# A change to a kernel

A Trainium2 kernel in raw Bass. Each change is traced through the code before it is run; then its result is given, and at the end why.

## The inputs

From the reference program:

~~~python
D_MODEL = 2048
BATCH = 1
SEQ = 256
DEPTH = 1
DEC_BATCH = 8
DEC_SEQ = 1
PAST_LEN = 1024
PAGE_SIZE = 128
A_HEADS = 8
A_DH = 128
A_W = A_HEADS * A_DH
MOBA_BLOCK = 256
MOBA_TOPK = 3
MOBA_Q_CHUNK = 32
T5_BUCKETS = 32
T5_MAX_DIST = 128
R_HEADS = 4
R_DK = 256
R_DV = 256
R_KW = R_HEADS * R_DK
R_VW = R_HEADS * R_DV
RET_CHUNK = 128
RET_ROPE_BASE = 10000.0
M_HEADS = 4
M_DH = 256
M_W = M_HEADS * M_DH
N_MEM = 256
D_FF = 5632
EPS = 1e-6
NEG_INF = -1e30
IN_SECTIONS = (A_W, A_W, A_W, R_KW, R_KW, R_VW, R_VW, M_W)
SPLIT_POINTS = tuple(int(s) for s in np.cumsum(IN_SECTIONS)[:-1])
IN_COLS = int(sum(IN_SECTIONS))
kernel_name = "hybrid_moba_retention_memory_decoder_step"
_drawn_inputs = setup_inputs
def setup_inputs(seed: int = 0) -> dict:
    key = jax.random.key(seed)
    ks = iter(jax.random.split(key, 48))
    n_pages = PAST_LEN // PAGE_SIZE
    used = DEC_BATCH * n_pages
    n_pool = used + used // 4
    def nrm(shape, scale):
        return jax.random.normal(next(ks), shape, jnp.float32) * scale
    def gain(shape):
        return 1.0 + nrm(shape, 0.05)
    page_table = jax.random.permutation(next(ks), n_pool)[:used].reshape(DEC_BATCH, n_pages).astype(jnp.int32)
    return {
        "x_prompt": nrm((BATCH, SEQ, D_MODEL), 1.0),
        "x_sample": nrm((DEC_BATCH, DEC_SEQ, D_MODEL), 1.0),
        "mem_prompt": nrm((BATCH, N_MEM, D_MODEL), 1.0),
        "cache_k": nrm((DEPTH, n_pool, PAGE_SIZE, A_HEADS, A_DH), 1.0),
        "cache_v": nrm((DEPTH, n_pool, PAGE_SIZE, A_HEADS, A_DH), 1.0),
        "cache_mem_k": nrm((DEPTH, DEC_BATCH, N_MEM, M_HEADS, M_DH), 1.0),
        "cache_mem_v": nrm((DEPTH, DEC_BATCH, N_MEM, M_HEADS, M_DH), 1.0),
        "state_ret": nrm((DEPTH, DEC_BATCH, R_HEADS, R_DK, R_DV), 0.1),
        "page_table": page_table,
        "t5_table": nrm((T5_BUCKETS, A_HEADS), 0.5),
        "ffn1_norm": gain((DEPTH, D_MODEL)),
        "ffn1_w1": nrm((DEPTH, D_MODEL, D_FF), D_MODEL ** -0.5),
        "ffn1_w3": nrm((DEPTH, D_MODEL, D_FF), D_MODEL ** -0.5),
        "ffn1_w2": nrm((DEPTH, D_FF, D_MODEL), D_FF ** -0.5),
        "mix_norm": gain((DEPTH, D_MODEL)),
        "mem_norm": gain((DEPTH, D_MODEL)),
        "w_in": nrm((DEPTH, D_MODEL, IN_COLS), D_MODEL ** -0.5),
        "w_mem_kv": nrm((DEPTH, D_MODEL, 2 * M_W), D_MODEL ** -0.5),
        "w_gate": nrm((DEPTH, D_MODEL, 3 * D_MODEL), D_MODEL ** -0.5),
        "b_gate": nrm((DEPTH, 3 * D_MODEL), 0.1),
        "w_br_moba": nrm((DEPTH, A_W, D_MODEL), A_W ** -0.5),
        "w_br_ret": nrm((DEPTH, R_VW, D_MODEL), R_VW ** -0.5),
        "w_br_mem": nrm((DEPTH, M_W, D_MODEL), M_W ** -0.5),
        "w_out": nrm((DEPTH, D_MODEL, D_MODEL), D_MODEL ** -0.5),
        "ffn2_norm": gain((DEPTH, D_MODEL)),
        "ffn2_w1": nrm((DEPTH, D_MODEL, D_FF), D_MODEL ** -0.5),
        "ffn2_w3": nrm((DEPTH, D_MODEL, D_FF), D_MODEL ** -0.5),
        "ffn2_w2": nrm((DEPTH, D_FF, D_MODEL), D_FF ** -0.5),
        "final_norm": gain((D_MODEL,)),
    }
def setup_inputs(seed=0):
    import zlib
    import numpy as np
    out = dict(_drawn_inputs(seed))
    spreads = {}
    factors = {'b_gate': 4.43, 'ffn2_norm': 3.003}
    for name, (base, spread) in spreads.items():
        noise = np.random.default_rng([zlib.crc32(name.encode()), seed]).standard_normal(out[name].shape)
        drawn = base * np.exp(spread * noise) if base else spread * noise
        out[name] = jnp.asarray(drawn.astype(out[name].dtype))
    for name, factor in factors.items():
        out[name] = (out[name] * factor).astype(out[name].dtype)
    return out
~~~

## The kernel

This version passes the check below. Parts that the changes do not touch are left out, as marked.

~~~python
import numpy as np
import concourse.bass as bass
import concourse.mybir as mybir
F32 = mybir.dt.float32
F32R = mybir.dt.float32r
I32 = mybir.dt.int32
ALU = mybir.AluOpType
ACT = mybir.ActivationFunctionType
AX = mybir.AxisListType
P = 128
D_MODEL, SEQ, DEC, PAST, PAGE = 2048, 256, 8, 1024, 128
A_HEADS, A_DH, MOBA_BLOCK, MOBA_TOPK, T5_BUCKETS, T5_MAX_DIST = 8, 128, 256, 3, 32, 128
R_HEADS, R_DK, R_DV, ROPE_BASE = 4, 256, 256, 10000.0
M_HEADS, M_DH, N_MEM = 4, 256, 256
BR_W = 1024
D_FF, EPS, NEG_INF = 5632, 1e-6, -1e30
N = SEQ + DEC
KT = D_MODEL // P
BT = BR_W // P
UK, UC = 8, 256
NPAGES = PAST // PAGE
N_BLOCKS = PAST // MOBA_BLOCK
HID = 16
FFN_BLOCKS = [(0, 16), (16, 16), (32, 12)]
B_MEM = 0
B_FFN1 = B_MEM + 2
FFN_BODIES = sum(n // 4 + 2 for _, n in FFN_BLOCKS)
B_IN = B_FFN1 + FFN_BODIES
B_IN_R, B_IN_M, B_IN_A = B_IN, B_IN + 4, B_IN + 5
B_GATE = B_IN + 8
B_OUT = B_GATE + 12
# ... lines 32 to 34 left out
C_QA, C_QR, C_QM = 0, 3 * BR_W, 7 * BR_W
GAMMA = [1.0 - 2.0 ** (-5 - h) for h in range(R_HEADS)]
def t5_bucket(n):
    exact = T5_BUCKETS // 2
    nf = np.maximum(n, 1).astype(np.float32)
    large = exact + (np.log(nf / exact) / np.float32(np.log(T5_MAX_DIST / exact))
                     * (T5_BUCKETS - exact)).astype(np.int32)
    return np.where(n < exact, n, np.minimum(large, T5_BUCKETS - 1))
def constants():
    half = R_DK // 2
    inv = (1.0 / (np.float32(ROPE_BASE) ** np.linspace(0.0, 1.0, half, dtype=np.float32))).astype(np.float32)
    pos = np.concatenate([np.arange(SEQ), np.full(DEC, PAST)]).astype(np.float32)
# ... lines 47 to 54 left out
    eye = np.eye(T5_BUCKETS, dtype=np.float32)
    return {
# ... lines 57 to 61 left out
        "bucket_prompt": np.ascontiguousarray(eye[:, t5_bucket(SEQ - 1 - np.arange(SEQ))]),
        "bucket_decode": np.ascontiguousarray(eye[:, t5_bucket(PAST - np.arange(PAST))]),
    }
def build(nc, d, o, sem, PS, block):
    base = -(-nc.sbuf_base // 64) * 64
    def at(name, shape, offset, dt=F32):
        return nc.alloc_sbuf_tensor_at(name, [P, *shape], dt, offset=base + offset)
# ... lines 69 to 73 left out
    A_SPLIT = A_RAW + 4 * UK * UC * 4
    A_EV = A_SPLIT + 4 * UK * UC * 4
    A_SMALL = A_EV + 8 * ROWT
    A_MID = A_SMALL + 2656
# ... lines 78 to 85 left out
    EV = at("EV", [8, N], A_EV)
# ... lines 87 to 94 left out
    ones = small("ones", [P])
    gT = small("gT", [P])
    rinv = small("rinv", [N])
    bias0 = small("bias0", [A_HEADS])
# ... lines 99 to 102 left out
    ptab = at("ptab", [DEC * NPAGES], A_MID + 33536, I32)
# ... lines 104 to 111 left out
    junk = at("junk", [D_MODEL], A_EV)
# ... lines 113 to 118 left out
    grow = at("grow", [P], A_EV)
    mkT0 = at("mkT0", [BT, N_MEM], A_MID)
    mvT0 = at("mvT0", [BT, N_MEM], A_MID + 8192)
    mkTok = at("mkTok", [2, BR_W], A_MID + 16384)
    mvTok0 = at("mvTok0", [2, BR_W], A_MID + 24576)
# ... lines 124 to 131 left out
    vrTok = at("vrTok", [2, BR_W], A_MID + 4 * T8)
# ... lines 133 to 136 left out
    vrS = at("vrS", [BR_W], HB + 2 * ROWT + 64)
    st = at("st", [2, 2, R_DV], HB + 2 * ROWT + 64)
    krTok = at("krTok", [2, BR_W], HB + 2 * ROWT + 64 + 4096)
    vB = at("vB", [2, BR_W], HB + 2 * ROWT + 64 + 4096)
# ... lines 141 to 144 left out
    sqb = at("sqb", [2, 2, SEQ], A_EV)
    attb = at("attb", [2, 2, SEQ], A_EV + 4096)
# ... lines 147 to 151 left out
    vaTok = at("vaTok", [2, BR_W], A_MID + 3 * T8)
    rows = at("rows", [3, BR_W], A_X)
    kaTok = at("kaTok", [2, BR_W], A_EV)
# ... lines 155 to 157 left out
    biasD = at("biasD", [NPAGES, A_HEADS], A_MID + 4 * T8 + 512)
    kvA = at("kvA", [V_RING, BR_W], A_MID)
    qBA = at("qBA", [2, BR_W], A_MID + 16384)
    orow = at("orow", [2, 2, P], A_EV + 4 * ROWT)
    DEC_A = A_MID + 24576
    Sb = at("Sb", [2, NPAGES, A_HEADS], A_EV + 4 * ROWT)
    accT = at("accT", [KT, N], A_X)
    omH = at("omH", [BT, N], HB, F32R)
    omL = at("omL", [BT, N], HB + T8, F32R)
    qmT = at("qmT", [BT, N], A_MID)
    mkT = at("mkT", [BT, N_MEM], A_MID + T8)
    mvTok = at("mvTok", [2, BR_W], A_MID + T8 + 8192)
    qmS = at("qmS", [BR_W], A_MID + T8 + 16384)
    kvM = at("kvM", [4, BR_W], A_MID + T8 + 20480)
    qBM = at("qBM", [2, BR_W], A_X)
# ... lines 173 to 182 stand in the diff
        g = where + 2 * w
        for k, n in enumerate(("mp", "mx", "se", "rd", "om", "eo", "t", "x1")):
            t[n] = at(f"{kind}_{n}", [DEC, heads], g + k * DEC * heads * 4)
        g += 8 * DEC * heads * 4
        t["oS"] = at(f"{kind}_oS", [BT, DEC], g)
        t["o2"] = at(f"{kind}_o2", [BT, DEC], g + 256)
        if kind == "A":
            t["gate"] = at("A_gate", [DEC, N_BLOCKS, heads], g + 512)
            t["excl"] = at("A_excl", [DEC, N_BLOCKS, heads], g + 1536)
            t["cmp"] = at("A_cmp", [DEC, heads], g + 2560)
        return t
# ... lines 194 to 200 stand in the diff
    pair_free = [sem(f"pair_free{p}") for p in range(2)]
    up_scaled, down_scaled, hid_hi, hid_ready = map(sem, ("up_scaled", "down_scaled", "hid_hi", "hid_ready"))
    gr_scaled, gate_scaled, merge_step = map(sem, ("gr_scaled", "gate_scaled", "merge_step"))
    sq_ready, sq_used, ms_ready, sqrt_ready, h_hi, h_ready = map(sem, (
        "sq_ready", "sq_used", "ms_ready", "sqrt_ready", "h_hi", "h_ready"))
    gain_turned, gain_set, mem_turned, mem_hi, mem_lo = map(sem, (
        "gain_turned", "gain_set", "mem_turned", "mem_hi", "mem_lo"))
    tok_sq, tok_ms, tok_sqrt, tok_diag, tok_ps, tok_r = map(sem, (
        "tok_sq", "tok_ms", "tok_sqrt", "tok_diag", "tok_ps", "tok_r"))
    x_turned, x_copied, kv_turned, kv_out = map(sem, ("x_turned", "x_copied", "kv_turned", "kv_out"))
# ... lines 211 to 216 left out
    gain_in, ident_in, rot_in, decay_in, t5_in, pt_in = map(sem, (
        "gain_in", "ident_in", "rot_in", "decay_in", "t5_in", "pt_in"))
    ones_set, mk_in = sem("ones_set"), sem("mk_in")
    stored = sem("stored")
    kept = sem("kept")
    turned, turn_out = sem("turned"), sem("turn_out")
    att_ps, att_sb, o_ps, o_sq, ms_ps, r_done, kd_ready, s_ps, s_out = map(sem, (
        "att_ps", "att_sb", "o_ps", "o_sq", "ms_ps", "r_done", "kd_ready", "s_ps", "s_out"))
    r_var, r_sqrt = sem("r_var"), sem("r_sqrt")
    st_sent = [sem(f"st_sent{p}") for p in range(2)]
    s_in = [sem(f"s_in{p}") for p in range(4)]
    vb_in = [sem(f"vb_in{p}") for p in range(2)]
    s_scaled, s_new, s_back = sem("s_scaled"), sem("s_new"), [
        sem(f"s_back{p}") for p in range(4)]
# ... lines 231 to 237 stand in the diff
    q_in = [sem(f"q_in{s}") for s in range(2)]
    qb_in = [sem(f"qb_in{s}") for s in range(2)]
    kq_ready = sem("kq_ready")
    gate_ps, sum_ps, d_sb, d_exp, d_max, d_maxall, d_logit = map(sem, (
        "gate_ps", "sum_ps", "d_sb", "d_exp", "d_max", "d_maxall", "d_logit"))
    own_ready, r_all_done, samp_sq, samp_ms, samp_var, samp_sqrt, m_done, a_done = map(sem, (
        "own_ready", "r_all_done", "samp_sq", "samp_ms", "samp_var", "samp_sqrt", "m_done", "a_done"))
    d_prob = sem("d_prob")
# ... lines 246 to 312 left out
    def sp_wide(sp, B, W, col, steps=(0, 1)):
# ... lines 314 to 335 left out
    def sp_gate_unit(sp, r, i, c, u):
        sp_unit_free(sp, i + (B_GATE + 4 * r), c, u)
# ... lines 338 to 346 left out
    def sp_page_number(sp, i, c, g):
        return sp.value_load(ptab[0:1, bass.ds(i * 2 * NPAGES + (c * NPAGES + g), 1)],
# ... lines 349 to 351 left out
        sp.wait_ge(kv_used[s], i4 + (DKA.base // 4 + 2 * c + g // 4))
        sp.dma_start(kvA[:, s, :], d["cache_k"][bass.ds(page, 1), :, :].rearrange("a p c -> (a p) c")
                     ).then_inc(page_full[s], 16)
    def sp_value_page(sp, page, k, g):
        s, _, used = v_slot(k, g)
        if used > 1:
            sp.wait_ge(kv_used[s], used - 1)
        sp.dma_start(kvA[:, s, :], d["cache_v"][bass.ds(page, 1), :, :].rearrange("a p c -> (a p) c")
                     ).then_inc(page_full[s], 16)
# ... lines 361 to 367 stand in the diff
            for c in range(2):
                sp.wait_ge(kv_used[3], i4 + (DKA.base // 4 + 2 * c - 2))
                sp.dma_start(qBA[:, c, :], scratch["qa"][bass.ds(i * 2 + c, 1), :].to_broadcast(
                    [P, BR_W])).then_inc(q_in[c], 16)
                for u in range(4):
                    nr, ni, n_c = (0, i, 1) if c == 0 else (1, 0, 0) if isinstance(i, int) else (0, i + 1, 0)
                    sp_unit_free(sp, ni + (B_GATE + 4 * nr), n_c, u)
                    pages = [sp_page_number(sp, i, c, 2 * u + j) for j in range(2)]
                    sp_gate_load(sp, nr, ni, n_c, u)
# ... lines 377 to 386 left out
        for k in range(DEC):
            for u in range(4):
                ni, n_c = (k // 2, 1) if k % 2 == 0 else (k // 2 + 1, 0)
                sp_unit_free(sp, B_GATE + 4 + ni, n_c, u)
                sp_gate_load(sp, *((1, ni) if ni < 4 else (2, 0)), n_c, u)
                for v in (8 * k + 2 * u + 4, 8 * k + 2 * u + 5):
                    if v < DEC * NPAGES:
# ... lines 394 to 410 left out
    def dve_split(dve, B, c, u, nk=UK, gate=False):
# ... lines 412 to 415 left out
    def nothing(*_):
        pass
    def split_body(split, eng, B, evac, nks=(8, 8, 8, 8), last=False, between=nothing):
        on_dve = split is dve_split
# ... lines 420 to 454 left out
    def pe_pair_free(pe, B, c, u):
        wait_count(pe, pair_free[u // 2], 2 * B + c)
    def pe_drained(pe, B):
        pe.wait_ge(pair_free[0], 2 * B)
        pe.wait_ge(pair_free[1], 2 * B)
    def pe_wide(pe, B, rhs, n=N, nk=UK, need=nothing, between=nothing):
# ... lines 461 to 472 left out
    def pe_ffn(pe, B0, which, first, sums):
        B, steps = B0, which * FFN_UPS
        for blk, (_, n) in enumerate(FFN_BLOCKS):
            if blk == 0:
                pe_wide(pe, B, (hH, hL), need=pe_h_needed(pe, 2 * which), between=first)
            with pe.Fori(1 if blk == 0 else 0, n // 4) as i:
                pe_wide(pe, i + B, (hH, hL))
            B += n // 4
            def hid_needed(slot):
                if slot < 2:
                    pe.wait_ge(hid_ready, steps + n // 4 * (slot + 1))
            if blk < 2:
                pe_wide(pe, B, (hidH, hidL), nk=n // 2, need=hid_needed)
                pe_wide(pe, B + 1, (hidH, hidL), nk=n // 2)
            else:
                pe_wide(pe, B, (hidH, hidL), nk=n // 2, need=hid_needed, between=lambda slot: sums(slot))
                pe_wide(pe, B + 1, (hidH, hidL), nk=n // 2, between=lambda slot: sums(8 + slot))
            B += 2
            steps += n // 2
    def pe_sums(pe, q, p):
        pe.wait_ge(sq_ready, 8 * q + p + 1)
        for k in range(2):
            last = nc.tensor.matmul(PS[:, 4, 0:N], ones[:, :], EV[:, 2 * (p % 4) + k, :],
                                    start=p == 0 and k == 0, stop=p == 7 and k == 1)
        last.then_inc(sq_used, 1)
    def pe_sums_between(pe, q):
        def between(slot):
            if slot % 2 and slot >= 3:
                pe_sums(pe, q, slot // 2 - 1)
        return between
    def pe_last_sum(pe, q):
        def between(slot):
            if slot == 0:
                pe_sums(pe, q, 7)
        return between
    def pe_gates(pe, r):
        def body(i):
            for c in range(2):
                B = i + (B_GATE + 4 * r)
# ... lines 512 to 537 left out
    def v_slot(k, g):
        v = NPAGES * k + g
        keys_full, keys_used = (DEC * NPAGES // 4, DKA.base // 4 + DEC * NPAGES // 4) if v % V_RING < 4 else (0, 0)
        return v % V_RING, 16 * (keys_full + v // V_RING + 1), keys_used + v // V_RING + 1
    def pe_value_page(pe, k, g):
        s, full, _ = v_slot(k, g)
        pe.wait_ge(page_full[s], full)
        for j in range(4):
            last = nc.tensor.matmul(PS[32 * j:32 * j + A_HEADS, row_bank(PAST_ROWS + k), 0:2 * P], DA["L"][:, k, g, :],
                                    kvA[:, s, 2 * j * P:2 * (j + 1) * P], start=g == 0, stop=g == NPAGES - 1)
# ... lines 548 to 552 left out
    def by_token(r):
        return r.unsqueeze(1).to_broadcast([P, 2, r.shape[1]])
    def ffn_evac_act(act, up0, i):
        def evac(B, c, pr):
            if pr == 0:
                act.wait_ge(up_scaled, i * 2 + (up0 + c + 1))
                nc.scalar.activation(EV[:, 2 * c:2 * c + 2, :], pair(0), ACT.Silu).then_inc(pair_free[0], 1)
        return evac
    def ffn_evac_dve(dve, up0, i):
        def evac(B, c, pr):
# ... lines 563 to 567 left out
            dve.wait_ge(pair_free[0], 2 * B + (c + 1))
            prod = EV[:, 4 + 2 * c:6 + 2 * c, :]
            nc.vector.tensor_tensor(prod, EV[:, 2 * c:2 * c + 2, :], pair(1), ALU.mult).then_inc(pair_free[1], 1)
            hi = hidH[:, bass.ds(i * 4 + 2 * c, 2), :]
            dve.wait_ge(pair_free[1], 2 * B + (c + 1))
# ... lines 573 to 577 left out
    def down_evac_dve(dve, down0, i):
        def evac(B, c, pr):
# ... lines 580 to 583 left out
            nc.vector.scalar_tensor_tensor(x2, pair(pr), 0.5, x2, ALU.mult, ALU.add).then_inc(pair_free[pr], 1)
        return evac
    def out_evac_dve(dve, i):
        def evac(B, c, pr):
            pair_made(dve, B, c, pr)
            x2 = xT[:, 8 * i + 4 * c + 2 * pr:8 * i + 4 * c + 2 * pr + 2, :]
            nc.vector.tensor_tensor(x2, pair(pr), x2, ALU.add).then_inc(pair_free[pr], 1)
        return evac
    def act_h_pair(act, q, g, p, B, c, pr):
        act.wait_ge(pair_free[pr], 2 * B + c + 1)
# ... lines 594 to 612 left out
    def dve_next_h(dve, q, g, i, add):
        def evac(B, c, pr):
            p = 4 * i + 2 * c + pr
            add(B, c, pr)
            if p:
                dve_h_lo(dve, q, g, p - 1)
        return evac
    def act_y_pair(act, p, B, c, pr):
        act.wait_ge(pair_free[pr], 2 * B + c + 1)
# ... lines 622 to 641 left out
    def pe_y(pe, p):
# ... lines 643 to 652 left out
        for k in range(2):
            for tt, (c0, n) in enumerate(((0, P), (P, P), (SEQ, DEC))):
                last = nc.tensor.matmul(PS[0:n, 4, tt:tt + 1], EV[:, 2 * (p % 4) + k, c0:c0 + n], ones[:, 0:1],
# ... lines 656 to 659 left out
        def between(slot):
            if slot % 2 and slot >= 3:
                pe_y(pe, slot // 2 - 1)
        return between
    FFN_UPS = 2 * sum(n // 4 for _, n in FFN_BLOCKS)
    def split_ffn(split, eng, B0, which, first, last_evac, last_between=lambda i: nothing):
        B, ups, downs = B0, which * FFN_UPS, which * 8 * len(FFN_BLOCKS)
        on_act = split is act_split
        up = ffn_evac_act if on_act else ffn_evac_dve
        for blk, (_, n) in enumerate(FFN_BLOCKS):
            if blk == 0:
                split_body(split, eng, B, up(eng, ups, 0), between=first)
            with eng.Fori(1 if blk == 0 else 0, n // 4) as i:
                split_body(split, eng, i + B, up(eng, ups, i))
            B += n // 4
            ups += n // 2
            for i in range(2):
                if blk < 2:
                    evac = nothing if on_act else down_evac_dve(eng, downs, i)
                else:
                    evac = last_evac(i, downs)
                split_body(split, eng, B + i, evac, last=which == 1 and blk == 2 and i == 1,
                           between=last_between(i) if blk == 2 and i == 1 else nothing)
            downs += 8
            B += 2
# ... lines 685 to 739 left out
    def pe_x_pair(pe, j):
        pe.wait_ge(x_in[j // 4], 16)
        if j >= 3:
            pe.wait_ge(x_copied, 1 + j - 2)
# ... lines 744 to 748 left out
    def act_x_samples(act):
        act.wait_ge(x_turned, 1)
        nc.scalar.activation(xT[:, :, SEQ:N], PS[:, 4, 0:KT * DEC].rearrange("p (a c) -> p a c", a=KT),
                             ACT.Copy).then_inc(x_copied, 1)
    def act_x_pair(act, j):
        act.wait_ge(x_turned, 2 + j)
        nc.scalar.activation(xT[:, 2 * j:2 * j + 2, 0:SEQ], PS[:, x_bank(j), :].rearrange("p (a c) -> p a c", a=2),
                             ACT.Copy).then_inc(x_copied, 1)
# ... lines 757 to 776 left out
    def pe_tok_rows(pe, n, bank, widths):
        pe.wait_ge(tok_diag, n + 1)
        for a, width in enumerate(widths):
            last = nc.tensor.matmul(PS[:, bank, a * P:a * P + width], ones[0:width, :], diag[0:width, a, 0:width],
                                    start=a == 0, stop=True, skip_group_check=True)
        last.then_inc(tok_ps, 1)
    def dve_tok_rows(dve, n, bank, out, width):
        dve.wait_ge(tok_ps, n + 1)
        nc.vector.tensor_copy(out, PS[:, bank, 0:width]).then_inc(tok_r, 1)
        dve.wait_ge(tok_r, n + 1)
# ... lines 787 to 789 left out
    def pe_kv_turn(pe, q):
        src, _, tt, g = kv_group(q)
        pe.wait_ge(pair_free[1], 2 * (q // 4) + g + 1)
        if q < 4:
            pe.wait_ge(x_copied, 9)
            pe.wait_ge(tok_r, 2)
        else:
            pe.wait_ge(kv_out, q - 3)
# ... lines 798 to 801 left out
    def act_kv_turn(act, q):
        _, dest, tt, g = kv_group(q)
        act.wait_ge(kv_turned, q + 1)
        nc.scalar.activation(dest[:, tt, g * 512:(g + 1) * 512], PS[:, 4 + q % 4, :], ACT.Copy).then_inc(kv_out, 1)
    def pe_retention(pe):
# ... lines 807 to 816 left out
        for h in range(R_HEADS):
# ... lines 818 to 837 left out
            for et in range(2):
                last = nc.tensor.matmul(PS[:, 5, 0:SEQ], ones[:, :], sqb[:, h % 2, et, :],
# ... lines 840 to 885 left out
    def sp_states(sp):
# ... lines 887 to 889 left out
        def load_v(b, p):
            sp.dma_start(vB[:, p % 2, :], scratch["vr"][bass.ds(b, 1), :].to_broadcast([P, BR_W])
# ... lines 892 to 897 left out
        sp.wait_ge(kept, 48)
# ... lines 899 to 970 left out
    KA = Kind("A", A_HEADS, 1, 1, True, qaT, kaT, vaTok, oaH, oaL, A_DH ** -0.5, M_HEADS)
# ... lines 972 to 1086 left out
    class Decode:
        def __init__(self, name, pages, heads, kv, qB, t, qscr, base, scale, oT, oL):
            self.name, self.pages, self.heads, self.kv, self.qB, self.t = name, pages, heads, kv, qB, t
            self.qscr, self.base, self.scale, self.oH, self.oL = qscr, base, scale, oT, oL
            self.dh = BR_W // heads
            self.et = self.dh // P
            self.q = 1 if name == "A" else 0
    DKM = Decode("M", 2, M_HEADS, kvM, qBM, DM, "qm", 0, M_DH ** -0.5, omH, omL)
    DKA = Decode("A", NPAGES, A_HEADS, kvA, qBA, DA, "qa", 2 * DEC * 2, A_DH ** -0.5, oaH, oaL)
    def sp_mem_pages(sp, values, i, p):
        K = DKM
        b = i * 2 + p
        if not values:
            wait_count(sp, kq_ready, i * 2 + (p - 1))
            sp.dma_start(K.qB[:, p, :], scratch[K.qscr][bass.ds(b, 1), :].to_broadcast([P, BR_W])
# ... lines 1102 to 1121 left out
        nc.vector.tensor_copy(K.t["S"][:, bass.ds(i * 2 + p, 1), :, :],
                              Sb[:, p:p + 1, 0:K.pages, 0:K.heads]).then_inc(kq_ready, 1)
    def dve_softmax(dve, link, K):
        t = K.t
        w = DEC * K.heads
        S, L = t["S"], t["L"]
        by = lambda x: x[:, :, :].unsqueeze(2).to_broadcast([P, DEC, K.pages, K.heads])
        if K.name == "A":
            dve.wait_ge(gate_ps, 1)
            g2 = PS[:, 0, 0:DEC * NPAGES * A_HEADS].rearrange("p (b n two h) -> p b n two h", b=DEC, two=2, h=A_HEADS)
# ... lines 1132 to 1150 left out
            for b in range(DEC):
                last = nc.vector.scalar_tensor_tensor(L[:, b, :, :], S[:, b, :, :], K.scale, biasD[:, :, :],
                                                      ALU.mult, ALU.add)
            link(last)
            for g in range(NPAGES):
                last = nc.vector.scalar_tensor_tensor(L[:, :, g, :], t["excl"][:, :, g * PAGE // MOBA_BLOCK, :],
                                                      NEG_INF, L[:, :, g, :], ALU.mult, ALU.add)
# ... lines 1158 to 1163 left out
        if K.name == "A":
            link(nc.vector.tensor_scalar(t["om"][:, :, :], PS[:, 1, 0:w].rearrange("p (h b) -> p b h", h=A_HEADS),
                                         K.scale, None, ALU.mult))
            link(nc.vector.tensor_tensor(t["om"][:, :, :], t["om"][:, :, :],
                                         bias0[:, :].unsqueeze(1).to_broadcast([P, DEC, A_HEADS]), ALU.add))
# ... lines 1169 to 1197 left out
    def pe_softmax(pe, K):
        w = DEC * K.heads
        if K.name == "A":
            pe.wait_ge(s_in_place, DEC)
            nc.tensor.matmul(PS[:, 1, 0:w], ones[:, :], own[:, :, :].rearrange("p h b -> p (h b)"),
                             start=True, stop=True)
            nc.tensor.matmul(PS[:, 0, 0:DEC * K.pages * K.heads], ones[:, :],
# ... lines 1205 to 1207 left out
        nc.tensor.matmul(PS[:, 3, 0:w], ones[:, :], K.t["se"][:, :, :].rearrange("p b h -> p (b h)"),
# ... lines 1209 to 1241 left out
    def scaled_evac(dve, dst, r, n=N):
        def evac(B, c, pr):
            pair_made(dve, B, c, pr)
            t = 4 * c + 2 * pr
            nc.vector.tensor_tensor(dst[:, t:t + 2, :], pair(pr, n), by_token(r), ALU.mult).then_inc(pair_free[pr], 1)
# ... lines 1247 to 1252 left out
    def silu_evac_act(act, dst):
        def evac(B, c, pr):
            act.wait_ge(gr_scaled, 2 * c + pr + 1)
            nc.scalar.activation(dst[:, 4 * c + 2 * pr:4 * c + 2 * pr + 2, :], pair(pr),
                                 ACT.Silu).then_inc(pair_free[pr], 1)
        return evac
    def rotate_evac(dve, n0, dst, scale):
        def evac(B, c, pr):
# ... lines 1261 to 1264 left out
            nc.vector.scalar_tensor_tensor(with_sin, pair(pr), scale, by_token(sinT[:, :]), ALU.mult,
                                           ALU.mult).then_inc(pair_free[pr], 1)
            dve.wait_ge(pair_free[pr], 2 * B + c + 1)
# ... lines 1268 to 1273 left out
    def gate_evac_act(act, i, r):
        def evac(B, c, pr):
# ... lines 1276 to 1281 left out
            last.then_inc(pair_free[0], 1)
        return evac
    def gate_evac_dve(dve, i, r):
        def evac(B, c, pr):
# ... lines 1286 to 1291 left out
            dve.wait_ge(pair_free[0], 2 * B + (c + 1))
            if r == 0:
                nc.vector.tensor_tensor(acc, gate, proj, ALU.mult).then_inc(pair_free[1], 1)
# ... lines 1295 to 1297 left out
            nc.vector.tensor_tensor(EV[:, 6:8, :], gate, proj, ALU.mult).then_inc(pair_free[1], 1)
            dve.wait_ge(pair_free[1], 2 * B + (c + 1))
# ... lines 1300 to 1308 left out
    def dve_page(dve, i, c, g):
# ... lines 1310 to 1315 left out
        for h in range(A_HEADS):
# ... lines 1317 to 1320 left out
        if g == NPAGES - 1:
            dve.wait_ge(kv_used[s], i * 4 + (n0 + 2 * c + 2))
            nc.vector.tensor_copy(DA["S"][:, bass.ds(i * 2 + c, 1), :, :], Sb[:, c:c + 1, :, :]
                                  ).then_inc(s_in_place, 1)
    def split_gates(split, eng, r):
        on_act = split is act_split
        def body(i):
            B = i + (B_GATE + 4 * r)
            evac = (gate_evac_act if on_act else gate_evac_dve)(eng, i, r)
            for c in range(2):
                nB, n_c = (B, 1) if c == 0 else (B + 1, 0)
                for j, (b, cc, u, nk) in enumerate(((B, c, 2, 4), (B, c, 3, 4), (nB, n_c, 0, UK), (nB, n_c, 1, UK))):
# ... lines 1333 to 1340 left out
                    if r == 1 and on_act and j == 3:
                        s, _, used = v_slot(2 * i + c, NPAGES - 1)
# ... lines 1343 to 1380 left out
    def dve_row_out(dve, n, out, pitch):
        dve.wait_ge(row_turned, n + 1)
        for et in range(2):
            c0 = et * (P + pitch)
            last = nc.vector.tensor_copy(out[:, et:BT:2, n % DEC:n % DEC + 1],
                                         PS[:, turn_bank(n), c0:c0 + 3 * (32 + 2 * pitch) + 1:32 + 2 * pitch].unsqueeze(2))
# ... lines 1387 to 1395 left out
    def pe_start_between(pe):
        def between(slot):
            if slot == 1:
                pe.wait_ge(mem_lo, 8)
                pe_tok_rows(pe, 0, 4, (P, P))
            if slot == 2:
                pe.wait_ge(tok_r, 1)
                pe_x_samples(pe)
                for j in range(3):
                    pe_x_pair(pe, j)
            if slot == 4:
                for j in range(3, 6):
                    pe_x_pair(pe, j)
            if slot == 6:
                pe_x_pair(pe, 6)
                pe_x_pair(pe, 7)
            if slot == 7:
# ... lines 1413 to 1418 stand in the diff
                act_x_samples(act)
                for j in range(3):
                    act_x_pair(act, j)
            if slot == 3:
                act.wait_ge(x_in[0], 16)
                act_tok_squares(act, xtok[:, 0, :], P, 2, (x_in[1], 16))
                act_tok_squares(act, xtok[:, 1, :], P, 3, (x_in[1], 16))
                act_tok_squares(act, stok[0:DEC, :], DEC, 4, (x_in[2], 16))
            if slot == 4:
                for j in range(3, 6):
                    act_x_pair(act, j)
                act_tok_root(act, 1, 2, 5)
            if slot == 5:
                act.wait_ge(x_copied, 4)
                for p in range(3):
                    act_h_hi(act, G_FFN1, p)
            if slot == 6:
                act_x_pair(act, 6)
                act_x_pair(act, 7)
                act.wait_ge(x_copied, 9)
                for p in range(3, 8):
                    act_h_hi(act, G_FFN1, p)
        return between
    def dve_start_between(dve, link):
        def between(slot):
            if slot == 0:
                dve_tok_rows(dve, 0, 4, rmem[:, :], N_MEM)
            if slot == 4:
                dve_tok_mean(dve, 1, 2, 5)
            if slot == 5:
                dve_tok_diag(dve, link, 1, 2, 5)
                for p in range(3):
                    dve_h_lo(dve, 0, G_FFN1, p)
            if slot == 6:
                for p in range(3, 8):
                    dve_h_lo(dve, 0, G_FFN1, p)
            if slot == 7:
                dve_tok_rows(dve, 1, 7, rinv[:, :], N)
        return between
    def kv_turn_between(turn_one, eng, q0, slots):
        def between(slot):
            if slot in slots:
                turn_one(eng, q0 + slots.index(slot))
        return between
    def dve_root_between(dve, link, q, then=nothing):
        def between(slot):
            if slot == 0:
                dve_mean(dve, q)
                dve_rinv(dve, link, q)
                then()
        return between
    def act_root_between(act, q):
        def between(slot):
            if slot == 0:
                act_root(act, q)
        return between
    def dve_last_lo_between(dve, q, g):
        def between(slot):
            if slot == 7:
                dve_h_lo(dve, q, g, 7)
# ... lines 1479 to 1484 left out
    def _(sp):
# ... lines 1486 to 1490 left out
        sp_wide(sp, 1, d["w_mem_kv"], BR_W)
        sp_ffn(sp, B_FFN1, d["ffn1_w1"], d["ffn1_w3"], d["ffn1_w2"])
        with sp.Fori(0, 4) as i:
            sp_wide(sp, i + B_IN_R, d["w_in"], i * BR_W + C_QR)
# ... lines 1495 to 1500 left out
        sp.wait_ge(kept, 64)
        for b in range(DEC):
            sp_mem_pages(sp, 0, b // 2, b % 2)
            if b >= 1:
                sp_wide_unit(sp, B_IN_A + (b + 3) // 8, d["w_in"], C_QA + BR_W * ((b + 3) // 8),
                             (b + 3) // 4 % 2, (b + 3) % 4)
        sp_wide_unit(sp, B_IN_A + 1, d["w_in"], C_QA + BR_W, 0, 3)
        first_apart(sp, DEC // 2, lambda i: [sp_mem_pages(sp, 1, i, p) for p in range(2)])
        sp_wide(sp, B_IN_A + 1, d["w_in"], C_QA + BR_W, steps=(1,))
        sp_wide(sp, B_IN_A + 2, d["w_in"], C_QA + 2 * BR_W)
        sp.wait_ge(pt_in, 16)
        sp_gates(sp)
        with sp.Fori(0, 2) as i:
            sp_wide(sp, i + B_OUT, d["w_out"], i * BR_W)
        sp_ffn(sp, B_FFN2, d["ffn2_w1"], d["ffn2_w3"], d["ffn2_w2"])
        sp.wait_ge(y_scaled, 1)
        sp.dma_start(o["y_prompt"][0:P, :], ytok[:, 0, :]).then_inc(y_sent, 16)
        sp.wait_ge(y_scaled, 2)
        sp.dma_start(o["y_sample"], ystok[0:DEC, :]).then_inc(y_sent, 16)
        sp.wait_ge(y_sent, 48)
    @block.gpsimd
# ... lines 1522 to 1534 stand in the diff
        pool.dma_start(cosT[:, :], d["cos"]).then_inc(rot_in, 16)
        pool.dma_start(sinT[:, :], d["sin"]).then_inc(rot_in, 16)
        pool.dma_start(kdecay[:, :, :], d["kdecay"]).then_inc(decay_in, 16)
        pool.dma_start(decay[:, :, :], d["decay"]).then_inc(decay_in, 16)
        pool.wait_ge(turn_out, turns_until("r"))
        pool.dma_start(scratch["vr"], vrS[0:DEC, :]).then_inc(kept, 16)
        pool.wait_ge(kept, 48)
        for h in range(R_HEADS):
            pool.wait_ge(s_out, h + 1)
            pool.dma_start(o["ret_state_prompt"][h].rearrange("(t p) e -> p t e", p=P),
                           st[:, h % 2, :, :]).then_inc(st_sent[h % 2], 16)
        pool.wait_ge(st_sent[0], 32)
        pool.wait_ge(st_sent[1], 32)
        pool.wait_ge(r_all_done, 1)
        pool.dma_start(mkT[:, :, :].rearrange("p a c -> p (a c)"), scratch["mkT"]).then_inc(mk_in, 16)
        pool.dma_start(mvTok[:, :, :], scratch["mv"].rearrange("(t p) c -> p t c", p=P)).then_inc(mk_in, 16)
        pool.wait_ge(turn_out, turns_until("m"))
        pool.dma_start(scratch["qm"], qmS[0:DEC, :]).then_inc(kept, 16)
        pool.wait_ge(kept, 64)
# ... lines 1554 to 1566 stand in the diff
        pool.dma_start(o["k_sample"], rows[0:DEC, 0, :]).then_inc(stored, 16)
        pool.dma_start(o["v_sample"], rows[0:DEC, 1, :]).then_inc(stored, 16)
        pool.dma_start(scratch["qa"], rows[0:DEC, 2, :]).then_inc(kept, 16)
        for h in range(A_HEADS):
            if h >= 2:
                pool.wait_ge(a_p, M_HEADS + h - 1)
            for it in range(2):
# ... lines 1574 to 1580 stand in the diff
        pool.dma_start(xT[:, :, :].rearrange("p a c -> p (a c)"), scratch["x"]).then_inc(x_back, 16)
        pool.wait_ge(x_back, 16)
    @block.tensor
    def _(pe):
        pe_start(pe)
# ... lines 1586 to 1592 stand in the diff
        pe_drained(pe, B_IN_M)
        pe.wait_ge(rot_done, 8)
        pe_turns(pe, "r")
        pe.wait_ge(turn_out, turns_until("r"))
        pe_retention(pe)
        pe.wait_ge(s_out, R_HEADS)
        pe_states(pe)
        pe.wait_ge(samp_sq, 1)
        for et in range(2):
            last = nc.tensor.matmul(PS[:, 5, 0:R_HEADS * DEC], ones[:, :],
# ... lines 1603 to 1608 left out
        pe.wait_ge(turn_out, turns_until("m"))
        pe.wait_ge(mk_in, 32)
        pe_attend(pe, KM)
        pe.wait_ge(a_lo, M_HEADS)
        pe_wide(pe, B_IN_A, (hH, hL))
        pe_drained(pe, B_IN_A + 1)
        pe_softmax(pe, DKM)
        pe_mem_values(pe)
        pe.wait_ge(m_done, 1)
# ... lines 1618 to 1630 stand in the diff
        pe_attend(pe, KA)
        pe.wait_ge(a_lo, M_HEADS + A_HEADS)
        pe_gates(pe, 0)
        pe_drained(pe, B_GATE + 4)
        pe_softmax(pe, DKA)
        pe_gates(pe, 1)
        pe_gates(pe, 2)
        def merged(slot):
            if slot < 2:
                pe.wait_ge(merge_step, 8 + 12 * (slot + 1))
        out_sums = pe_sums_between(pe, 1)
        pe_wide(pe, B_OUT, (mgH, mgL), need=merged, between=out_sums)
        pe_wide(pe, B_OUT + 1, (mgH, mgL), between=lambda slot: out_sums(8 + slot))
        pe_ffn(pe, B_FFN2, 1, pe_last_sum(pe, 1), pe_y_between(pe))
        pe_y(pe, 7)
    @block.scalar
    def _(act):
# ... lines 1648 to 1666 left out
        act_tok_squares(act, mtok[:, 1, :], P, 1, (mem_in[3], 16))
        act_tok_root(act, 0, 0, 2)
        split_body(act_split, act, 0, nothing, between=act_start_between(act))
        split_body(act_split, act, 1, nothing, between=kv_turn_between(act_kv_turn, act, 0, (3, 4, 5, 6)))
        split_ffn(act_split, act, B_FFN1, 0, kv_turn_between(act_kv_turn, act, 4, (3, 4, 5, 6)),
                  lambda i, downs: act_next_h(act, 1, G_MIX, i))
        split_body(act_split, act, B_IN_R, nothing, between=act_root_between(act, 0))
        split_body(act_split, act, B_IN_R + 1, nothing)
        split_body(act_split, act, B_IN_R + 2, nothing)
# ... lines 1676 to 1681 stand in the diff
        act_states(act)
        act.wait_ge(samp_var, 1)
        nc.scalar.activation(rt[:, 0:R_HEADS * DEC], rs[:, 0:R_HEADS * DEC], ACT.Sqrt).then_inc(samp_sqrt, 1)
        act.wait_ge(r_all_done, 1)
        split_body(act_split, act, B_IN_M, nothing)
        act_turns(act, "m")
        act_attend(act, KM)
        split_body(act_split, act, B_IN_A, nothing)
        act_softmax(act, DKM)
        act_mem_values(act)
        act.wait_ge(m_done, 1)
# ... lines 1693 to 1699 stand in the diff
        split_gates(act_split, act, 0)
        act_softmax(act, DKA)
        split_gates(act_split, act, 1)
        split_gates(act_split, act, 2)
        for i in range(2):
            split_body(act_split, act, B_OUT + i, act_next_h(act, 2, G_FFN2, i))
        split_ffn(act_split, act, B_FFN2, 1, act_root_between(act, 1), lambda i, downs: act_y(act, i))
        act_y_out(act, 7)
# ... lines 1708 to 1715 left out
    def _(dve):
        link = Link(dve, dve_link)
        for j in range(4):
            dve_mem_lo(dve, j)
        dve_split(dve, 0, 0, 0)
        for j in range(4, 8):
            dve_mem_lo(dve, j)
        dve_split(dve, 0, 0, 1)
        dve_tok_mean(dve, 0, 0, 2)
# ... lines 1725 to 1734 stand in the diff
        split_body(dve_split, dve, B_IN_R + 2, scaled_evac(dve, vrT, rinv[:, :]))
        split_body(dve_split, dve, B_IN_R + 3, silu_evac_dve(dve))
        dve.wait_ge(decay_in, 32)
        dve.wait_ge(turn_out, turns_until("r"))
        dve_retention(dve, link)
        dve_states(dve)
        dve.wait_ge(row_out, DEC)
        states_away(dve)
# ... lines 1743 to 1757 left out
        split_body(dve_split, dve, B_IN_M, scaled_evac(dve, qmT, rinv[:, :]))
        dve_attend(dve, link, KM)
        split_body(dve_split, dve, B_IN_A, scaled_evac(dve, qaT, rinv[:, :]), between=lambda b: dve_mem_scores(dve, b // 2, b % 2))
        dve.wait_ge(kq_ready, DEC)
        dve_softmax(dve, link, DKM)
        dve_zero_rows(dve, MEM_ROWS)
        dve_mem_values(dve)
        dve.wait_ge(row_out, 2 * DEC)
# ... lines 1766 to 1784 stand in the diff
        dve.wait_ge(row_out, 3 * DEC)
        dve_decode_out(dve, link, DKA, a_done)
        split_gates(dve_split, dve, 2)
        dve.wait_ge(x_back, 16)
        for i in range(2):
            split_body(dve_split, dve, B_OUT + i, dve_next_h(dve, 2, G_FFN2, i, out_evac_dve(dve, i)),
                       between=dve_last_lo_between(dve, 2, G_FFN2) if i else nothing)
        split_ffn(dve_split, dve, B_FFN2, 1, dve_root_between(dve, link, 1),
                  lambda i, downs: down_evac_dve(dve, downs, i))
# ... lines 1794 to 1804 left out
_INS = {
    "x_prompt": (SEQ, D_MODEL), "x_sample": (DEC, D_MODEL), "mem_prompt": (N_MEM, D_MODEL),
    "cache_k": (-1, PAGE, BR_W), "cache_v": (-1, PAGE, BR_W),
    "cache_mem_k": (DEC, N_MEM, BR_W), "cache_mem_v": (DEC, N_MEM, BR_W),
    "state_ret": (DEC, R_HEADS, R_DK, R_DV), "page_table": (1, DEC * NPAGES), "t5_table": (T5_BUCKETS, A_HEADS),
    "ffn1_norm": (D_MODEL,), "ffn1_w1": (D_MODEL, D_FF), "ffn1_w3": (D_MODEL, D_FF), "ffn1_w2": (D_FF, D_MODEL),
    "mix_norm": (D_MODEL,), "mem_norm": (D_MODEL,), "w_in": (D_MODEL, 8 * BR_W), "w_mem_kv": (D_MODEL, 2 * BR_W),
    "w_gate": (D_MODEL, 3 * D_MODEL), "b_gate": (3 * D_MODEL,), "w_br_moba": (BR_W, D_MODEL),
    "w_br_ret": (BR_W, D_MODEL), "w_br_mem": (BR_W, D_MODEL), "w_out": (D_MODEL, D_MODEL),
# ... lines 1814 to 1816 left out
_OUTS = {
    "y_prompt": ((SEQ, D_MODEL), (1, SEQ, D_MODEL)), "y_sample": ((DEC, D_MODEL), (DEC, 1, D_MODEL)),
    "k_prompt": ((SEQ, BR_W), (1, 1, SEQ, A_HEADS, A_DH)), "v_prompt": ((SEQ, BR_W), (1, 1, SEQ, A_HEADS, A_DH)),
    "mem_k_prompt": ((N_MEM, BR_W), (1, 1, N_MEM, M_HEADS, M_DH)),
    "mem_v_prompt": ((N_MEM, BR_W), (1, 1, N_MEM, M_HEADS, M_DH)),
    "ret_state_prompt": ((R_HEADS, R_DK, R_DV), (1, 1, R_HEADS, R_DK, R_DV)),
    "k_sample": ((DEC, BR_W), (1, DEC, 1, A_HEADS, A_DH)), "v_sample": ((DEC, BR_W), (1, DEC, 1, A_HEADS, A_DH)),
# ... lines 1824 to 1836 left out
        PS = ctx.enter_context(nc.psum_tensor("PS", [P, 8, 512], F32))
# ... lines 1838 to 1841 left out
~~~

## The check

Each version is built for the chip and then run in the instruction-level simulator with its race detector on. The run must end, and the outputs must be finite and agree with the reference within bounds. A version can fail by a data race, a semaphore race, a deadlock, NaN or inf, wrong values, a read of memory that it has not written, or a refusal by the build. The simulator fills memory that was never written with NaN and refuses most reads of bytes that still belong to an earlier tile.

## Change 1, to the kernel above

~~~diff
--- before.py
+++ after.py
@@ -173,10 +173,12 @@
     mgH = at("mgH", [KT, N], A_MID, F32R)
     mgL = at("mgL", [KT, N], A_MID + KT * ROWT, F32R)
     assert A_MID + 34816 + 2 * T8 <= nc.sbuf_usable_end - base
-    t5w = at("t5w", [A_HEADS], A_EV)
-    bkp = at("bkp", [SEQ], A_EV + 64)
-    bkd = at("bkd", [PAST], A_EV + 1088)
-    t5row = at("t5row", [2 * SEQ], A_EV + 5184)
+    T5 = A_MID + 32768
+    t5w = at("t5w", [A_HEADS], T5)
+    bkp = at("bkp", [SEQ], T5 + 64)
+    bkd = at("bkd", [PAST], T5 + 1088)
+    t5row = at("t5row", [2 * SEQ], T5 + 5184)
+    biasD0 = at("biasD0", [NPAGES * A_HEADS], T5 + 7232)
     def dec_tiles(kind, where, pages, heads):
         w = DEC * pages * heads * 4
         t = {n: at(f"{kind}_{n}", [DEC, pages, heads], where + k * w) for k, n in enumerate(("S", "L"))}
@@ -194,7 +196,7 @@
     DA = dec_tiles("A", DEC_A, NPAGES, A_HEADS)
     DM = dec_tiles("M", A_EV, 2, M_HEADS)
     scratch = {n: nc.dram_tensor(f"scratch_{n}", list(s), F32, kind="Internal").ap() for n, s in {
-        "t5": (A_HEADS, P, 2 * SEQ), "qa": (DEC, BR_W), "vr": (DEC, BR_W), "qm": (DEC, BR_W),
+        "t5": (A_HEADS, P, 2 * SEQ), "qa": (DEC, BR_W), "vr": (DEC, BR_W), "qm": (DEC, BR_W), "biasD": (P, NPAGES * A_HEADS),
         "mkT": (P, BT * N_MEM), "mv": (N_MEM, BR_W), "x": (P, KT * N)}.items()}
     raw_full = [sem(f"raw_full{u}") for u in range(4)]
     hi_ready, split_ready, unit_used = sem("hi_ready"), sem("split_ready"), sem("unit_used")
@@ -231,7 +233,7 @@
     a_s, a_p, a_max, a_exp, a_norm, a_pt, a_ptc, a_o, a_hi, a_lo = map(sem, (
         "a_s", "a_p", "a_max", "a_exp", "a_norm", "a_pt", "a_ptc", "a_o", "a_hi", "a_lo"))
     bias_in = [sem(f"bias_in{p}") for p in range(2)]
-    t5_ps, t5_ready = sem("t5_ps"), sem("t5_ready")
+    t5_ps, t5_ready, t5_kept = sem("t5_ps"), sem("t5_ready"), sem("t5_kept")
     kv_full = [sem(f"kv_full{s}") for s in range(4)]
     kv_used = [sem(f"kv_used{s}") for s in range(V_RING)]
     page_full = [sem(f"page_full{s}") for s in range(V_RING)]
@@ -361,7 +363,7 @@
     def sp_gates(sp):
         for u in range(4):
             sp_gate_unit(sp, 0, 0, 0, u)
-        sp.wait_ge(kept, 96)
+        sp.wait_ge(kept, 80)
         sp.wait_ge(a_lo, A_HEADS + M_HEADS)
         def body(i):
             i4 = i * 4 if isinstance(i, int) else sp.snap(i * 4)
@@ -1413,6 +1415,33 @@
                 pe.wait_ge(x_copied, 7)
                 pe_tok_rows(pe, 1, 7, (P, P, DEC))
         return between
+    def pe_t5(pe):
+        pe.wait_ge(t5_in, 48)
+        pe.wait_ge(kv_out, 6)
+        nc.tensor.matmul(PS[0:A_HEADS, 5, 0:SEQ], t5w[0:T5_BUCKETS, :], bkp[0:T5_BUCKETS, :], start=True, stop=True)
+        for g in range(NPAGES):
+            nc.tensor.matmul(PS[:, 4, A_HEADS * g:A_HEADS * (g + 1)], bkd[0:T5_BUCKETS, g * P:(g + 1) * P],
+                             t5w[0:T5_BUCKETS, :], start=True, stop=True)
+        nc.tensor.matmul(PS[:, 4, 64:64 + A_HEADS], ones[0:1, :], t5w[0:1, :],
+                         start=True, stop=True).then_inc(t5_ps, 1)
+    def dve_t5(dve):
+        dve.wait_ge(t5_ps, 1)
+        nc.vector.memset(t5row[0:A_HEADS, SEQ:2 * SEQ], NEG_INF)
+        nc.vector.tensor_copy(biasD0[:, :], PS[:, 4, 0:64])
+        nc.vector.tensor_copy(bias0[:, :], PS[:, 4, 64:64 + A_HEADS])
+        nc.vector.tensor_copy(t5row[0:A_HEADS, 0:SEQ], PS[0:A_HEADS, 5, 0:SEQ]).then_inc(t5_ready, 1)
+    def pe_first_between(pe):
+        kv_turns = kv_turn_between(pe_kv_turn, pe, 4, (3, 4, 5, 6))
+        def between(slot):
+            kv_turns(slot)
+            if slot == 7:
+                pe_t5(pe)
+        return between
+    def dve_first_between(dve):
+        def between(slot):
+            if slot == 7:
+                dve_t5(dve)
+        return between
     def act_start_between(act):
         def between(slot):
             if slot == 2:
@@ -1522,13 +1551,23 @@
     def _(pool):
         nc.gpsimd.memset(tsum[:, :, :], 1.0)
         nc.gpsimd.memset(ones[:, :], 1.0).then_inc(ones_set, 1)
+        pool.wait_ge(x_copied, 9)
+        pool.wait_ge(tok_r, 2)
+        pool.dma_start(t5w[0:T5_BUCKETS, :], d["t5_table"]).then_inc(t5_in, 16)
+        pool.dma_start(bkp[0:T5_BUCKETS, :], d["bucket_prompt"]).then_inc(t5_in, 16)
+        pool.dma_start(bkd[0:T5_BUCKETS, :], d["bucket_decode"]).then_inc(t5_in, 16)
         pool.wait_ge(kv_out, 8)
         pool.dma_start(o["mem_k_prompt"].rearrange("(t p) c -> p t c", p=P), mkTok[:, :, :]).then_inc(stored, 16)
         pool.dma_start(o["mem_v_prompt"].rearrange("(t p) c -> p t c", p=P), mvTok0[:, :, :]).then_inc(stored, 16)
         pool.dma_start(scratch["mv"].rearrange("(t p) c -> p t c", p=P), mvTok0[:, :, :]).then_inc(kept, 16)
         pool.dma_start(scratch["mkT"], mkT0[:, :, :].rearrange("p a c -> p (a c)")).then_inc(kept, 16)
+        pool.wait_ge(t5_ready, 1)
+        pool.dma_start(scratch["t5"], t5row[0:A_HEADS, :].unsqueeze(1).to_broadcast([A_HEADS, P, 2 * SEQ])
+                       ).then_inc(t5_kept, 16)
+        pool.dma_start(scratch["biasD"], biasD0[:, :]).then_inc(t5_kept, 16)
         pool.wait_ge(kept, 32)
         pool.wait_ge(stored, 32)
+        pool.wait_ge(t5_kept, 32)
         pool.wait_ge(pair_free[0], 2 * B_IN)
         pool.wait_ge(pair_free[1], 2 * B_IN)
         pool.dma_start(scratch["x"], xT[:, :, :].rearrange("p a c -> p (a c)")).then_inc(x_kept, 16)
@@ -1554,13 +1593,7 @@
         pool_softmax(pool, DKM)
         pool.wait_ge(m_done, 1)
         pool.dma_start(ptab[0:1, :], d["page_table"]).then_inc(pt_in, 16)
-        pool.dma_start(t5w[0:T5_BUCKETS, :], d["t5_table"]).then_inc(t5_in, 16)
-        pool.dma_start(bkp[0:T5_BUCKETS, :], d["bucket_prompt"]).then_inc(t5_in, 16)
-        pool.dma_start(bkd[0:T5_BUCKETS, :], d["bucket_decode"]).then_inc(t5_in, 16)
-        pool.wait_ge(t5_ready, 1)
-        pool.dma_start(scratch["t5"], t5row[0:A_HEADS, :].unsqueeze(1).to_broadcast([A_HEADS, P, 2 * SEQ])
-                       ).then_inc(kept, 16)
-        pool.wait_ge(kept, 80)
+        pool.dma_start(biasD[:, :, :].rearrange("p g h -> p (g h)"), scratch["biasD"]).then_inc(t5_in, 16)
         pool.wait_ge(turn_out, turns_until("a"))
         pool.dma_start(o["v_prompt"].rearrange("(t p) c -> p t c", p=P), vaTok[:, :, :]).then_inc(stored, 16)
         pool.dma_start(o["k_prompt"].rearrange("(t p) c -> p t c", p=P), kaTok[:, :, :]).then_inc(stored, 16)
@@ -1574,7 +1607,7 @@
                 diag = bass.AP(tensor=scratch["t5"].tensor, offset=h * P * 2 * SEQ + SEQ - 1 - it * P,
                                ap=[[2 * SEQ - 1, P], [1, SEQ]])
                 pool.dma_start(bias[:, h % 2, it, :], diag).then_inc(bias_in[h % 2], 16)
-        pool.wait_ge(kept, 96)
+        pool.wait_ge(kept, 80)
         pool.wait_ge(stored, 96)
         pool_softmax(pool, DKA)
         pool.wait_ge(merge_step, 8 + 3 * 8)
@@ -1586,7 +1619,7 @@
         pe.wait_ge(ones_set, 1)
         pe_wide(pe, 0, (memH, memL), N_MEM, need=lambda slot: pe_mem_needed(pe, slot), between=pe_start_between(pe))
         pe_wide(pe, 1, (memH, memL), N_MEM, between=kv_turn_between(pe_kv_turn, pe, 0, (3, 4, 5, 6)))
-        pe_ffn(pe, B_FFN1, 0, kv_turn_between(pe_kv_turn, pe, 4, (3, 4, 5, 6)), pe_sums_between(pe, 0))
+        pe_ffn(pe, B_FFN1, 0, pe_first_between(pe), pe_sums_between(pe, 0))
         pe_wide(pe, B_IN_R, (hH, hL), need=pe_h_needed(pe, 1), between=pe_last_sum(pe, 0))
         with pe.Fori(1, 4) as i:
             pe_wide(pe, i + B_IN_R, (hH, hL))
@@ -1618,13 +1651,6 @@
         with pe.Fori(1, 3) as i:
             pe_wide(pe, i + B_IN_A, (hH, hL))
         pe_drained(pe, B_GATE)
-        pe.wait_ge(t5_in, 48)
-        nc.tensor.matmul(PS[0:A_HEADS, 3, 0:SEQ], t5w[0:T5_BUCKETS, :], bkp[0:T5_BUCKETS, :], start=True, stop=True)
-        for g in range(NPAGES):
-            nc.tensor.matmul(PS[:, 2, A_HEADS * g:A_HEADS * (g + 1)], bkd[0:T5_BUCKETS, g * P:(g + 1) * P],
-                             t5w[0:T5_BUCKETS, :], start=True, stop=True)
-        nc.tensor.matmul(PS[:, 2, 64:64 + A_HEADS], ones[0:1, :], t5w[0:1, :],
-                         start=True, stop=True).then_inc(t5_ps, 1)
         pe_turns(pe, "a")
         pe.wait_ge(turn_out, turns_until("a"))
         pe.wait_ge(own_ready, 1)
@@ -1676,6 +1702,7 @@
         split_body(act_split, act, B_IN_R + 3, silu_evac_act(act, grT))
         act.wait_ge(stored, 32)
         act.wait_ge(kept, 32)
+        act.wait_ge(t5_kept, 32)
         act_turns(act, "r")
         act.wait_ge(kept, 48)
         act_retention(act)
@@ -1693,7 +1720,6 @@
         states_away(act)
         split_body(act_split, act, B_IN_A + 1, nothing)
         split_body(act_split, act, B_IN_A + 2, nothing)
-        act.wait_ge(kept, 80)
         act.wait_ge(x_kept, 16)
         act_turns(act, "a")
         act_attend(act, KA)
@@ -1725,10 +1751,11 @@
         dve_tok_diag(dve, link, 0, 0, 2)
         split_body(dve_split, dve, 0, scaled_evac(dve, mkT0, rmem[:, :], N_MEM), between=dve_start_between(dve, link))
         split_body(dve_split, dve, 1, scaled_evac(dve, mvT0, rmem[:, :], N_MEM))
-        split_ffn(dve_split, dve, B_FFN1, 0, nothing, lambda i, downs: dve_next_h(
+        split_ffn(dve_split, dve, B_FFN1, 0, dve_first_between(dve), lambda i, downs: dve_next_h(
             dve, 1, G_MIX, i, down_evac_dve(dve, downs, i)), lambda i: dve_last_lo_between(dve, 1, G_MIX))
         dve.wait_ge(stored, 32)
         dve.wait_ge(kept, 32)
+        dve.wait_ge(t5_kept, 32)
         split_body(dve_split, dve, B_IN_R, rotate_evac(dve, 0, qrT, 1.0),
                    between=dve_root_between(dve, link, 0, lambda: dve_rotations(dve, link)))
         split_body(dve_split, dve, B_IN_R + 1, rotate_evac(dve, 4, krT, R_DK ** -0.5))
@@ -1766,19 +1793,17 @@
         dve_decode_out(dve, link, DKM, m_done)
         for k, dst in ((1, kaT), (2, vaT)):
             split_body(dve_split, dve, B_IN_A + k, scaled_evac(dve, dst, rinv[:, :]))
-        dve.wait_ge(t5_ps, 1)
-        nc.vector.memset(t5row[0:A_HEADS, SEQ:2 * SEQ], NEG_INF)
-        nc.vector.tensor_copy(biasD[:, :, :].rearrange("p g h -> p (g h)"), PS[:, 2, 0:64])
-        nc.vector.tensor_copy(bias0[:, :], PS[:, 2, 64:64 + A_HEADS])
-        nc.vector.tensor_copy(t5row[0:A_HEADS, 0:SEQ], PS[0:A_HEADS, 3, 0:SEQ]).then_inc(t5_ready, 1)
+        dve.wait_ge(pair_free[0], 2 * B_GATE)
+        dve.wait_ge(pair_free[1], 2 * B_GATE)
         nc.vector.tensor_copy(vaS[:, :, :], vaT[:, :, SEQ:N])
         nc.vector.tensor_tensor(own[:, :, :], qaT[:, :, SEQ:N], kaT[:, :, SEQ:N], ALU.mult).then_inc(own_ready, 1)
-        dve.wait_ge(kept, 96)
+        dve.wait_ge(kept, 80)
         dve.wait_ge(stored, 96)
         dve_attend(dve, link, KA)
         dve.wait_ge(x_kept, 16)
         split_gates(dve_split, dve, 0)
         dve.wait_ge(s_in_place, DEC)
+        dve.wait_ge(t5_in, 64)
         dve_softmax(dve, link, DKA)
         dve_zero_rows(dve, PAST_ROWS)
         split_gates(dve_split, dve, 1)
~~~

### Trace

1. The diff, in order.
 - `t5w`, `bkp`, `bkd` and `t5row` move from `A_EV` to `T5 = A_MID + 32768`. `biasD0` is added at T5+7232.
 - DRAM `scratch["biasD"]` (128 x 64) and semaphore `t5_kept` are added.
 - `sp_gates` waits for `kept` 80 instead of 96.
 - New `pe_t5` and `dve_t5` use PSUM banks 4 and 5 and run at slot 7 of the first FFN1 body.
 - The pool loads the T5 inputs early, stores `t5` and `biasD` to scratch on `t5_kept`, and waits for 32. After `m_done` it loads `biasD` back, which takes `t5_in` to 64. One later `kept` wait falls to 80.
 - On PE the old block goes. ACT and DVE gain `t5_kept` 32, and ACT loses `kept` 80.
 - DVE loses the old block, gains `pair_free` waits for 2*B_GATE and `t5_in` 64, and its `kept` 96 becomes 80.

2. Space. `t5w` is at 0..32, `bkp` at 64..1088, `bkd` at 1088..5184, `t5row` at 5184..7232 and `biasD0` at 7232..7488. None overlap. The end is A_MID+40256. T8 = 8*264*4 = 8448, so the existing assert already covers A_MID+34816+16896 = A_MID+51712. The region does not grow.

3. Who lives under T5 early? `mvTok0` is at A_MID+24576 for 8192 bytes and ends at 32768, exactly where T5 begins. The token tiles (`xtok`, `stok`) have unprinted addresses. The pool waits `x_copied` 9 and `tok_r` 2 before its loads. `x_copied` 9 means all eight x pairs and the samples were turned. `tok_r` 2 follows the row sums, which need ACT's squares of `xtok` and `stok`. Those waits cover every printed token read.

4. Could FFN1's `hidH`/`hidL` or the memory tiles lie at T5? Their lines are left out. Bounding `HB`: if it were A_MID+34816, `krTok` at HB+6272 = A_MID+41088 would overlap `vrTok` (A_MID+33792..41984), and both are retention token tiles. That placement is unlikely, and no printed line puts hidden data under T5.

5. PSUM on entry. `act_kv_turn` reads bank `4 + q % 4`. Turns 4, 5, 6 and 7 use banks 4, 5, 6 and 7. `kv_out` reaches 5 after q=4 and 6 after q=5. `pe.wait_ge(kv_out, 6)` therefore frees exactly banks 4 and 5, while ACT may still read 6 and 7. The wide matmuls accumulate two pairs of two tiles each; the printed side work of these bodies stays in banks 4 and up, so no accumulating group is shared.

6. The matmuls. Bank 4 holds columns 0..63 in eight writes and 64..71 in the ninth; bank 5 holds [0:8, 0:256]. Each is single-shot with start and stop. Per the Trainium skill's PSUM page, `first_mm` clears bits and not data, so earlier columns survive because nothing accumulates there. Operand partitions are 32, 32 and 1, all loaded after `t5_in` 48, plus `ones`.

7. PSUM on exit. The next user of bank 4 is `pe_sums` in FFN1's last block, after `sq_ready`. Can it overtake `dve_t5`'s copies? The squares come from x pairs that `down_evac_dve` finishes, many DVE instructions after `dve_t5`. The Trainium skill calls the VectorE queue strict FIFO, and `hid` evacuations with completion waits lie between. Bank 5 is next reused in retention, behind `t5_kept`, hence behind `t5_ready`.

8. Deadlock at slot 7. PE needs `t5_in` 48, which needs `x_copied` 9 and `tok_r` 2 from body 0, and `kv_out` 6 from ACT's slots 3 and 4. DVE needs `t5_ps` from PE's slot 7. `dve_start_between` has the same shape: at slot 7 `dve_tok_rows(dve, 1, 7, ...)` waits for PE's slot 7 `pe_tok_rows`. The evacuation for c=0 was already needed at PE slot 6. No circular wait appears.

9. `t5_ready` increments on the last DVE copy. The memset and the other two copies precede it on the same in-order engine and write disjoint bytes. All outputs are fp32 in SBUF, and each copy has one PSUM input. `bias0` is a small tile of its own, 32 bytes, and `rinv`'s rewrites do not reach it.

10. T5 reuse. The B_IN_R tiles span 4*T8 = 33792, past 32768. DVE waits `t5_kept` 32 before B_IN_R. ACT's `silu_evac_act` into `grT` runs before ACT's own `t5_kept` wait; is that an early overwrite? It waits `gr_scaled`, which the DVE body after the DVE wait produces, so it is ordered. `vrTok` is written in `act_turns(act, "r")`, after ACT's wait. The pool's `cosT`, `sinT` and decay loads follow its own `t5_kept` wait. `t5w`/`bkp`/`bkd` reads ended before `t5_ps`.

11. Counting `kept`: mv 16, mkT 32, vr 48, qm 64, qa 80. Every old 96 is now 80, and the waits for 48 and 64 precede those values unchanged. `stored` still reaches 96. `t5_kept` has two DMAs and only full-count waits.

12. The diagonal bias reads of `scratch["t5"]` are issued by the pool after its `t5_kept` 32, so the data has landed.

13. `biasD` reload. It is at A_MID+33792+512 = 34304..34560. `kvM` spans A_MID+28928..45312 and covers it; the pool issues after `m_done`, when the memory values have been consumed. Afterwards `vaTok` ends at 33536, `ptab` at 33792, and DA's `cmp` at 24576+8960 = 33536. `scratch["biasD"]` was completed at `t5_kept` 32. Its reader, `dve_softmax(dve, link, DKA)`, sits behind `t5_in` 64 = 48+16. PE's wait for 48 cannot be met by the fourth DMA, issued far later.

14. Removed waits. ACT's `kept` 80 guarded `kaTok` at `A_EV` from the old `t5row`, no longer there; `DM` at `A_EV` is finished by `m_done`, which ACT still awaits. DVE's `t5_ps` implied drained evacuations before `own` and `vaS` read `kaT` and `vaT`; the two `pair_free` waits at 2*B_GATE state that directly, the same count as `pe_drained(pe, B_GATE)`. PE's banks 2 and 3 have no T5 reader left before `pe_turns(pe, "a")`.

15. Weighing. No fault was found. The riskiest access is the early write of T5 and of banks 4 and 5; `pool.wait_ge(x_copied, 9)`, `pool.wait_ge(tok_r, 2)`, `pe.wait_ge(kv_out, 6)` and the `t5_kept` waits close it on the printed lines. The residual risk is an unprinted tile under T5. The forecast is a pass.

Verdict before the run: it passes the check (chance of passing: 85 in 100).

### Result

The version passed the check. It also gave the right result on a Trainium2 chip.

## Why change 1 passed

A near version failed with a data race:

~~~text
RaceCondition: Single-core race (core 0)
READ(vaT_114) without proper synchronization with prior op WRITE(vaT_114) which is DVE instruction #849, but this READ is only synchronized with DVE instructions through #847.
Prior Instruction I-21197 : DVE TensorTensor wait:S[unit_used]>=216 out=[dt.float32@vaT_114_set+1584:[[2112, 128], [1, 528]]] in=[dt.float32@PS_set+1024:[[4096, 128], [512, 2], [1, 264]], dt.float32@rinv_62_set:[[264, 128], [0, 2], [1, 264]]] op=AluOpType.mult  update:S[pair_free1]++1
Current Instruction I-21200 : DVE TensorCopy out=[dt.float32@vaS_119_set:[[64, 128], [1, 64]]] in=[dt.float32@vaT_114_set+256:[[2112, 128], [264, 8], [1, 8]]] 
~~~

From that version to this one:

~~~diff
--- before.py
+++ after.py
@@ -1794,4 +1794,6 @@
         for k, dst in ((1, kaT), (2, vaT)):
             split_body(dve_split, dve, B_IN_A + k, scaled_evac(dve, dst, rinv[:, :]))
+        dve.wait_ge(pair_free[0], 2 * B_GATE)
+        dve.wait_ge(pair_free[1], 2 * B_GATE)
         nc.vector.tensor_copy(vaS[:, :, :], vaT[:, :, SEQ:N])
         nc.vector.tensor_tensor(own[:, :, :], qaT[:, :, SEQ:N], kaT[:, :, SEQ:N], ALU.mult).then_inc(own_ready, 1)
~~~

The easiest place to break is the hand-over on the vector engine from the last projection body to the decode copies. The change takes `dve.wait_ge(t5_ps, 1)` away from this place, into `dve_t5` in the first FFN1 body. In the kernel before it, PE issued the old T5 matmuls after `pe_drained(pe, B_GATE)`, so that wait also showed that every evacuation before `B_GATE` had completed. It protected `vaT` in the passing kernel.

The near version lacked the two replacement waits. Its message names the pair. The write is the `scaled_evac` of `vaT` at element 1584 = 6*264, tiles 6 and 7, with `update:S[pair_free1]++1`. The read is the `TensorCopy` into `vaS` from all eight tiles at column 256. That read was ordered only through DVE instruction #847, while the write was #849.

The deciding rule, enforced in the message, is that on the vector engine a read after a write needs a wait or an explicit drain between them; queue order and, by the Trainium skill's VectorE page, the DRAIN after each op do not suffice.

`B_IN_A + 2` is `B_GATE - 1`, and each body adds two to each `pair_free`. Hence `dve.wait_ge(pair_free[1], 2 * B_GATE)` is met only after that last write, and the `pair_free[0]` wait covers the other pair. The same two waits order `kaT` before `own`. The chip gave the right result with the waits; no chip run of the near version is shown.

The trace in hindsight. The forecast was right. Step 14 decided it: it listed the removed `t5_ps` wait, saw that it had implied finished evacuations, and matched the two `pair_free` waits to it at the right count, 2*B_GATE. The recounts hold: T5 ends at A_MID+40256, `biasD` at 34304..34560, `kept` at 80, `t5_in` at 64. Step 15 named the early T5 writes as riskiest, whereas the near run failed at `vaT`. Steps 3 and 4 rested on unprinted addresses, with "That placement is unlikely" a guess; step 10 took the extent of the B_IN_R tiles from `vrTok`'s offset. The pass settles these doubts for the simulator, and the chip's result agrees.

To carry over. When a block moved elsewhere takes a cross-engine wait with it, check which same-engine writes that wait had also shown complete, and find the wait that now covers each later read on that engine.
